# A change to a kernel

A Trainium2 kernel in raw Bass. Each change is traced through the code before it is run; then its result is given, and at the end why.

## The inputs

From the reference program:

~~~python
D_MODEL = 1024
BATCH = 1
SEQ = 256
DEPTH = 2
GRID_W = 64
HEAD_DIM = 128
ATTN_WIDTH = D_MODEL
N_HEADS = ATTN_WIDTH // HEAD_DIM
N_KV_HEADS = 2
GROUP = N_HEADS // N_KV_HEADS
KV_WIDTH = N_KV_HEADS * HEAD_DIM
Q_BLOCK = 128
ROPE_THETA = 10000.0
ROPE_HALF = HEAD_DIM // 2
POOL_WINDOWS = (2, 4, 8, 16)
N_POOL_GROUPS = 4
POOL_WIDTH = D_MODEL // 2
POOL_GROUP_DIM = POOL_WIDTH // N_POOL_GROUPS
IN_COLS = ATTN_WIDTH + 2 * KV_WIDTH + POOL_WIDTH + 2 * D_MODEL
N_PEER_HEADS = 8
PEER_QUERY_DIM = 512
SUBKEY_DIM = PEER_QUERY_DIM // 2
N_KEYS = 128
N_EXPERTS = N_KEYS * N_KEYS
PEER_TOPK = 16
TOKEN_BLOCK = 128
N_ADA = 6
EPS = 1e-6
CTX_LEN = 256
N_HEADS_2 = 16
HEAD_DIM_2 = D_MODEL // N_HEADS_2
D_FF = 2816
N_MIXERS = 2
NA_KH_MAX = 8
NA_KW = 16
NA_QC = 16
NA_KBW = 2 * NA_KW
CONV_W = 3
ROPE_BASE = 10000.0
N_MOD = 9
N_NA_LAYERS = (DEPTH + N_MIXERS - 1) // N_MIXERS
N_CONV_LAYERS = DEPTH // N_MIXERS
DN_ALPHA = (2.0 * DEPTH) ** 0.25
LN_EPS = 1e-6
def setup_inputs(seed=0):
    out = dict(first_inputs(seed))
    for name, value in second_inputs(seed + 1).items():
        if name != "x":
            out[name + "_2"] = value
    return out
def setup_inputs(seed=0):
    import zlib
    import numpy as np
    out = dict(_drawn_inputs(seed))
    spreads = {}
    factors = {'ada_b': 3.935,
     'norm_mix_w': 3.745,
     'q_norm_w': 8.0,
     'k_norm_w': 8.0,
     'pool_scale': 4.09,
     'norm_ffn_w': 2.795,
     'ctx_2': 200.0,
     'ada_b_2': 4.44,
     'na_rpb_2': 64.0,
     'c_ctx_2': 8.0}
    for name, (base, spread) in spreads.items():
        noise = np.random.default_rng([zlib.crc32(name.encode()), seed]).standard_normal(out[name].shape)
        drawn = base * np.exp(spread * noise) if base else spread * noise
        out[name] = jnp.asarray(drawn.astype(out[name].dtype))
    for name, factor in factors.items():
        out[name] = (out[name] * factor).astype(out[name].dtype)
    return out
~~~

## The kernel

This version passes the check below. Parts that the changes do not touch are left out, as marked.

~~~python
from collections import namedtuple
import numpy as np
import concourse.bass as bass
from concourse import mybir
from concourse.alu_op_type import AluOpType as ALU
F32 = mybir.dt.float32
F32R = mybir.dt.float32r
U32 = mybir.dt.uint32
ACT = mybir.ActivationFunctionType
AX = mybir.AxisListType
P = 128
D = 1024
KT = D // P
T = 256
TT = T // P
DEPTH = 2
GRID_W = 64
EPS = 1e-6
HEADS, KV_HEADS, HEAD_DIM = 8, 2, 128
# ... lines 20 to 27 left out
FF_TILES = 22
ROWS = T // GRID_W
NA_KW = 16
RPB_H, RPB_W = 15, 31
# ... lines 32 to 39 stand in the diff
POOL_MIX_AFTER = 28
UNIT = 1024
HALF = UNIT // 2
EARLY_COLUMNS = 7
FOLDED_BESIDE_VALUES = (range(4, 119, 5), range(4, 88, 6))
MIXED_FOLDS = [("fold2", n // 3) if n % 3 == 2 else ("fold1.1", n - n // 3) for n in range(21)] + \
              [("fold1.1", 14), ("fold1.1", 15)]
COEFFICIENTS_AT = (120, 92)
Stage = namedtuple("Stage", "name units split source q s r g")
def folds_after():
    out = {}
    def put(stage, units, name, columns):
        assert len(units) == len(columns), (stage, len(units), len(columns))
        for k, column in zip(units, columns):
            out[stage, k] = (name, column)
# ... lines 55 to 61 stand in the diff
        put(f"query.{l}", range(3, 32, 4), name, columns[24:32])
    one = list(range(6 * KT))
    beside_layer(0, "fold1.0", one[16:48])
    beside_layer(1, "fold1.1", one[16:48])
# ... lines 66 to 68 left out
    for k, (name, column) in place_of.items():
        put("expert_v.0", (k,), name, [column])
    put("expert_v.1", FOLDED_BESIDE_VALUES[1], "fold2", two[EARLY_COLUMNS:21])
    put("ffn.0.0", rows_of((2, 3, 4) + tuple(range(10, 21))), "fold2", two[21:35])
# ... lines 73 to 81 left out
def plan():
# ... lines 83 to 85 left out
    def add(name, units, split, groups=0, source=None, skip=0):
# ... lines 87 to 107 left out
    add("ffn.0.0.x", 3 * FF_TILES, True, FF_TILES, source="ffn.0.0")
    add("kv_ctx", 16, True, 8, source="qkv_matrix", skip=8)
    add("qkv", 24, True, 16, source="qkv_matrix")
# ... lines 111 to 114 left out
    add("conv_o", KT, True)
    add("ffn.1.1", 3 * FF_TILES, True, FF_TILES)
    folds = folds_after()
    fold_at = {}
# ... lines 119 to 130 stand in the diff
            if (name, k) in folds:
# ... lines 132 to 143 stand in the diff
    ends = list(starts.values())[1:] + [len(order)]
    spans = dict(zip(starts, zip(starts.values(), ends)))
    return out, order, place, spans, folded, fold_at, placed
COLUMNS = [("final_norm", KT)]
for _l in range(DEPTH):
    COLUMNS += [(f"ada_b.{_l}", 48), (f"norm_mix.{_l}", KT), (f"norm_ffn.{_l}", KT), (f"q_norm.{_l}", 1),
# ... lines 150 to 153 left out
def operands_made():
    order = []
    for l in range(DEPTH):
        order += [(f"w_in.{l}", KT), (f"pool_o.{l}", POOL_GROUPS), (f"attn_o.{l}", KT), (f"w_out.{l}", KT),
# ... lines 158 to 168 left out
    at, out = 0, {}
# ... lines 170 to 176 left out
    at, out = 0, {}
# ... lines 178 to 189 left out
        self.at = {}
    def __call__(self, name, k=1):
        self.at[name] = self.at.get(name, 0) + k
        return self.at[name]
def build(nc, ctx, stream, columns, tables, x_in, ctx_in, rpb, c_rows, norm_rows, head_rows, h_spill, c_spill, gate_spill, out):
    stages, order, place, spans, folded_units, fold_at, _ = plan()
    fold_after = folds_after()
    made = operands_made()
# ... lines 198 to 201 left out
    def sem(name):
        return ctx.enter_context(nc.semaphore(name))
    X = sb("X", [P, KT, T])
    xhl_at = -(-nc.sbuf_base // 32) * 32
    XHL = sb("XHL", [P, KT, 2, T], F32R)
    XH, XL = XHL[:, :, 0, :], XHL[:, :, 1, :]
# ... lines 208 to 211 left out
    side = sb("side", [P, 3072])
# ... lines 213 to 217 left out
    HOT = BATCH * P
# ... lines 219 to 231 left out
    mean_d = sb("mean_d", [P, P])
    eps = sb("eps", [P, 1])
    mod1 = sb("mod1", [P, DEPTH, 48])
    mod2 = sb("mod2", [P, 72 * DEPTH + 40])
    def second_mod(l, a, b, side=0):
        at = 72 * DEPTH if side else 72 * l
        return mod2[:, at + a:at + b]
    scale = sb("scale", [P, KT])
# ... lines 240 to 243 left out
    c_kept = sb("c_kept", [P, 2, D // 2])
# ... lines 245 to 251 left out
    XT = X[:, :, :].rearrange("p k t -> p (k t)").rearrange("p (n w) -> p n w", w=D)
    CHUNKS = [(tt, half) for half in range(2) for tt in range(TT)]
    def tokens_of(c):
        tt, half = CHUNKS[c]
        return XT[:, tt, HALF * half:HALF * (half + 1)]
    def stat(at, n=1):
        return small[:, at:at + n]
    TOTAL, LOCAL, SPREAD, APART, BETWEEN, MEAN, VARIANCE, DEVIATION, INVERSE, OFFSET = (0, 4, 8, 12, 14, 16, 18, 20, 22, 24)
    bank = ctx.enter_context(nc.psum_tensor("bank", [P, 8, 512], F32))
    banks = [bank[:, i, :] for i in range(8)]
# ... lines 262 to 265 left out
    def A(at, n):
        return arena[:, at:at + n]
    def tiles(at, n, w=T):
        return arena[:, at:at + n * w].rearrange("p (n w) -> p n w", w=w)
    def spread(view, n):
        return view.unsqueeze(1).broadcast_to([P, n, view.shape[-1]])
    def column(name, k=0, n=1):
# ... lines 273 to 278 stand in the diff
    TAB1 = 23552
    PAD, S2, S4, S8, S16, PM = 25216, 26304, 27392, 28208, 28752, 29024
    MODUL, ATTNO, MERGED = 12288, 8192, 14336
    HEAD_BANKS = (4, 5, 0, 1)
# ... lines 283 to 290 left out
    QT, KTL, KTC, TMP, VNAT = 16384, 18432, 22528, 26624, 28672
# ... lines 292 to 310 left out
    def heads_of(at, tt, keys=False):
# ... lines 312 to 328 left out
    def gate_row(half):
        return arena[:, GATE_ROW + HALF * half:GATE_ROW + HALF * (half + 1)]
    def norm_row(n, which, half):
        at = NORM_ROWS[n] + D * which + HALF * half
        return arena[:, at:at + HALF]
    raw_ready = [sem(f"raw_ready{i}") for i in range(4)]
    hi_ready = sem("hi_ready")
    lo_ready = sem("lo_ready")
    halves_free = sem("halves_free")
# ... lines 338 to 344 stand in the diff
    constants_set = sem("constants_set")
    c_loaded = sem("c_loaded")
    rows_loaded = sem("rows_loaded")
# ... lines 348 to 353 left out
    c_ready = sem("c_ready")
    folded = sem("folded")
    mod_ready = sem("mod_ready")
    squares_ready = sem("squares_ready")
    stat_ready = sem("stat_ready")
    rms_ready = sem("rms_ready")
    m_ready = sem("m_ready")
    xh_ready = sem("xh_ready")
    xl_ready = sem("xl_ready")
# ... lines 363 to 369 left out
    x_done = sem("x_done")
# ... lines 371 to 456 left out
    CTX_FROM = 103
    def ctx_tile_at(j, late):
        k, rest = divmod(j - late - CTX_FROM, 3)
# ... lines 460 to 462 left out
    def sum_closed(engine, st, half):
        engine.wait_ge(halves_free, SLOTS + 2 * (st.s + st.units - 1) + half + 1)
    @block.sync
    def _(sp):
        seen = Seen()
        def released(q):
            name, k = order[q]
            if name in fold_at:
                return folded, folds_by(name, k)
            st = stages[name]
            return (lo_ready, 2 * (st.s + k) + 2) if st.split else (raw_used, st.r + k + 1)
        def load(q):
            name, k = order[q]
            source = fold_at[name] if name in fold_at else stages[name].source
            if q >= 4:
# ... lines 478 to 484 stand in the diff
        def load_values(l):
            st = stages[f"expert_v.{l}"]
            sp.wait_ge(onehots_free, 2 + BATCHES * (l + 1))
            at, end = spans[st.name]
            for j in range(KEYS):
                if j >= 4:
                    sp.wait_ge(gate_done, KEYS * l + j - 3)
                sp.wait_ge(h_stored[j % 2], 16 * (KEYS // 2 * l + j // 2 + 1))
                load_h(l, j)
                upto = place[st.name, j + 1] if j + 1 < KEYS else end
# ... lines 495 to 497 left out
        for st in stages.values():
# ... lines 499 to 507 left out
            for k in range(4 if st.units >= 4 else st.units):
                q = st.q + k
                if q >= 4:
                    sp.wait_ge(*released(q - 4))
                sp.dma_start(raw[:, q % 4, :], stream[st.source + k, :, :]).then_inc(raw_ready[q % 4], 16)
            rounds = (st.units - 4) // 4
            if rounds > 0:
                per = 8 if st.split else 4
                with sp.Fori(0, rounds) as i:
                    for b in range(4):
                        q = st.q + 4 + b
                        s, v = released(q - 4)
                        sp.wait_ge(s, v + per * i)
                        sp.dma_start(raw[:, q % 4:q % 4 + 1, :],
                                     stream[bass.ds(st.source + 4 + b + 4 * i, 1), :, :]
                                     .rearrange("a p n -> p a n")).then_inc(raw_ready[q % 4], 16)
            for k in range(4 + 4 * max(rounds, 0), st.units):
                q = st.q + k
                sp.wait_ge(*released(q - 4))
                sp.dma_start(raw[:, q % 4, :], stream[st.source + k, :, :]).then_inc(raw_ready[q % 4], 16)
        for c, (tt, half) in enumerate(CHUNKS):
            sp.wait_ge(out_ready, c + 1)
            sp.dma_start(out[:, tt, HALF * half:HALF * (half + 1)], tokens_of(c)).then_inc(stored, 16)
# ... lines 531 to 542 stand in the diff
        for n in range(2):
            pool.dma_start(c_rows_at[:, n * D:(n + 1) * D], c_rows[1 + n, :, :]).then_inc(rows_loaded, 16)
        for l in range(DEPTH):
            if l:
                pool.wait_ge(xl_ready, made["w_in.1"])
# ... lines 548 to 553 left out
            if l == 0:
                pool.wait_ge(c_ready, 2)
# ... lines 556 to 567 left out
            pool.wait_ge(halves_free, SLOTS + 2 * (U.s + KEYS))
# ... lines 569 to 573 left out
        for k in range(KT):
            if k >= 2:
                pool.wait_ge(xl_ready, made["ffn.0.0"] - KT + k - 1)
            pool.dma_start(HS[:, k % 2, :], ctx_in[:, k, :]).then_inc(ctx_staged[k % 2], 16)
        pool.wait_ge(xl_ready, made["ffn.0.0"])
# ... lines 579 to 591 left out
        for n, name in enumerate(("ffn.0.0.x", "qkv")):
            pool.wait_ge(xl_ready, made[name])
# ... lines 594 to 629 left out
    def _(act):
        seen = Seen()
        steps = Steps()
        raws = {}
        def hi(st, k, i=0, per=0):
            s, q = st.s + k, place[st.name, k]
            for half in range(2):
                if half == 0:
                    act.wait_ge(raw_ready[q % 4], 16 * (q // 4 + 1) + 4 * per * i)
                n = 2 * s + half
                act.wait_ge(halves_free, n + 1 + 2 * per * i)
                act.activation(wh[:, n % 4, :], raw[:, q % 4, HALF * half:HALF * (half + 1)],
                               ACT.Copy).then_inc(hi_ready, 1)
# ... lines 643 to 648 left out
        def group_done(st, k, i=0, per=0):
            act.wait_ge(halves_free, SLOTS + 2 * (st.s + k + 1) + 2 * per * i)
        def product(st, evacuate=None, a=0, b=None, then=None, opened=False, both=False):
            b = st.units if b is None else b
            def take(k, i, per):
                if evacuate is not None:
                    group_done(st, k, i, per)
                    bank = banks[OPENED + k] if opened and k < 2 else banks[4 + (st.g + k) % 2]
                    evacuate(k + per * i, bank, 2 + st.g + k + 1 + per * i)
            def step(k, i, per):
                hi(st, k + 1, i, per)
                take(k, i, per)
            if opened:
                hi(st, 2)
                take(0, 0, 0)
                take(1, 0, 0)
                a = 2
            count = b - a - (b == st.units)
            rounds = count // 4 if count >= 8 and st.name not in mixed_stages else 0
            if rounds:
                with act.Fori(0, rounds) as i:
                    for k in range(a, a + 4):
                        step(k, i, 4)
            for k in range(a + 4 * rounds, a + count):
                step(k, 0, 0)
            if b == st.units:
                if then is not None:
                    hi(then, 0)
                if both:
                    hi(then, 1)
                take(b - 1, 0, 0)
# ... lines 680 to 684 left out
        def to_arena(at, func=ACT.Copy, scale=1.0):
# ... lines 686 to 689 left out
        def pairs(st, nin, func, hooks=None, then=None, opened=False):
# ... lines 691 to 745 left out
        def operand(ks, source, shift=None, pair=first_pair):
            for k in ks:
                act.wait_ge(m_ready, seen("m_ready"))
                if shift is None:
                    act.activation(pair[0][:, k, :], source[:, k, :], ACT.Copy).then_inc(xh_ready, 1)
                else:
                    act.activation(pair[0][:, k, :], source[:, k, :], ACT.Identity, bias=shift(k)).then_inc(xh_ready, 1)
        def squares(view, sq, semaphore, name):
            for k in range(KT):
                if name is not None:
                    act.wait_ge(semaphore, seen(name))
                act.activation(A(sq + k * T, T), view[:, k, :], ACT.Square).then_inc(squares_ready, 1)
        def root(bank, dst):
            act.wait_ge(stat_ready, seen("stat_ready"))
            act.activation(dst, bank, ACT.Sqrt, bias=eps[:, 0:1]).then_inc(rms_ready, 1)
        def take_table(func):
            act.activation(small[:, UNREAD:UNREAD + 1], eps[:, 0:1], func)
        def token_root(bank, func, dst, updates=0):
            if updates:
                act.wait_ge(view_ready, 1 + KT * updates)
            root(bank[:, 0:T], dst)
            take_table(func)
        def copy_sum(st):
            for half in range(2):
                sum_closed(act, st, half)
                act.activation(token_sums[:, 0, HALF * half:HALF * (half + 1)], banks[half][:, :],
# ... lines 772 to 798 stand in the diff
                act.wait_ge(head_sums, 6 * l + n)
                act.activation(A(HEAD_ROOTS + at, width), A(SQUARE_SUMS + at, width), ACT.Sqrt, bias=eps[:, 0:1],
                               scale=1.0 / HEAD_DIM).then_inc(head_rms, 1)
            def normed_heads(tt, heads):
                for h in heads:
                    source = banks[6 + tt][:, (h - HEADS) * P:(h - HEADS + 1) * P] if h >= HEADS else \
# ... lines 805 to 815 stand in the diff
            normed_heads(0, range(0, 4))
            product(st, None, 11, 12)
            normed_heads(0, range(4, 8))
            group_done(st, ROW_UNITS - 1)
            for tt in range(TT):
                square_heads(tt, banks[6 + tt], D, KV_HEADS * HEAD_DIM)
            for tt in range(TT):
                act.activation(A(VN, 2 * T).rearrange("p (g n w) -> p g n w", g=KV_HEADS, w=P)[:, :, tt, :],
                               banks[6 + tt][:, T:2 * T].rearrange("p (g w) -> p g w", w=P),
                               ACT.Copy).then_inc(first_values, 1)
# ... lines 826 to 835 left out
            if l == 0:
                act.wait_ge(rows_loaded, 32)
                act.activation(c_rows_at, c_rows_at, ACT.Silu).then_inc(c_ready, 1)
            po = stages[f"pool_o.{l}"]
            product(st, to_arena(PROJ, ACT.Sigmoid), 16, 25)
            for c in range(5):
                act.wait_ge(head_turned, 5 * l + c + 1)
                act.activation(A(ROPED + 512 * c, 512), banks[TURN_BANKS[c]][:, :], ACT.Copy).then_inc(roped, 1)
# ... lines 844 to 850 left out
            def exps(h):
# ... lines 852 to 854 left out
                for qb in range(TT):
                    if hh >= 2:
                        act.wait_ge(transposed, hh - 1)
                    act.activation(A(PR + (h % 2) * 512 + qb * T, T), banks[HEAD_BANKS[h % 4]][:, qb * T:(qb + 1) * T],
                                   ACT.Exp, bias=small[:, o + 2 + qb:o + 3 + qb], scale=softmax_scale,
                                   accum_out=small[:, o + 4 + qb:o + 5 + qb]).then_inc(exp_done, 1)
# ... lines 861 to 914 left out
            for u in range(KEYS):
# ... lines 916 to 922 left out
                for b in batches_of(u):
                    act.wait_ge(unweighted_ready, first + b + 1)
                    act.wait_ge(onehots_free, first + b + 1)
                    for n, part in weighed_by_scalar(b):
                        t = BATCH * b + n
                        last = act.activation(by_weight[b % 2][:, n, part, :], unweighted[:, n * P:(n + 1) * P], ACT.Copy,
                                              scale=weight_parts[part][:, t:t + 1])
# ... lines 930 to 959 left out
        ctx_tiles, modul, rms = tiles(CTX, KT), tiles(TMP, KT), A(RMS2, T)
# ... lines 961 to 971 left out
        def token_statistics(n):
            for c in range(len(CHUNKS)):
                act.wait_ge(local_mean, len(CHUNKS) * n + c + 1)
                act.activation(A(SQUARED + HALF * c, HALF), tokens_of(c), ACT.Square, bias=stat(LOCAL + c),
                               accum_out=stat(SPREAD + c)).then_inc(spread_ready, 1)
            act.wait_ge(variance_ready, n + 1)
            act.activation(stat(DEVIATION, TT), stat(VARIANCE, TT), ACT.Sqrt, bias=eps[:, 0:1],
                           scale=1.0 / D).then_inc(deviation_ready, 1)
        def boundary(n):
            token_statistics(n)
            act.wait_ge(inverse_ready, n + 1)
            part = XT[:, 0, T:D]
# ... lines 984 to 993 left out
            for k in (2, 3):
                act.activation(modul[:, k, :], turned_tile(n, k), ACT.Identity, bias=coef[:, 1, k:k + 1],
                               scale=coef[:, 0, k:k + 1]).then_inc(moved_here, 1)
# ... lines 997 to 1017 left out
        st = stages["kv_ctx"]
# ... lines 1019 to 1031 left out
        product(st, None, 15, 16, then=stages["qkv"])
        values(st, 2)
        st = stages["qkv"]
        product(st, to_arena(QT), 0, 16)
        product(st, None, 16, 24, then=stages["na_o"])
        values(st, 0)
        before = DEPTH * HEADS
        def exps2(n):
# ... lines 1040 to 1043 left out
            for i in range(2):
                act.activation(A(PR2 + (n % 2) * 1024 + i * 512, 512), banks[PAIR_BANKS[n % 2] + i][:, :], ACT.Exp,
                               bias=small[:, o + 2 + i:o + 3 + i], scale=1.0,
# ... lines 1047 to 1077 left out
        st = stages["conv_o"]
# ... lines 1079 to 1091 left out
    def _(dve):
        seen = Seen()
        steps = Steps()
        tt_op = dve.tensor_tensor
        MUL, ADD, SUB = ALU.mult, ALU.add, ALU.subtract
        def step(ins):
            ins.then_inc(dve_step, steps.one())
        def settle():
            dve.wait_ge(dve_step, steps.n)
        def lo(st, k, i=0, per=0):
            s, q = st.s + k, place[st.name, k]
            for half in range(2):
                n = 2 * s + half
                dve.wait_ge(hi_ready, n + 1 + 2 * per * i)
                tt_op(wl[:, n % 4, :], raw[:, q % 4, HALF * half:HALF * (half + 1)], wh[:, n % 4, :].bitcast(F32),
                      SUB).then_inc(lo_ready, 1)
            if (st.name, k) in fold_after and not st.name.startswith("expert_v"):
                fold(st.name, *fold_after[st.name, k])
        def fold_context(host, n):
# ... lines 1111 to 1113 left out
            unit = raw[:, q % 4, :].rearrange("p (n w) -> p n w", w=D // 2)
            dve.scalar_tensor_tensor(unread_experts[:, :, :], unit, 1.0, c_context[:, :, :], MUL, MUL, accum_out=second_mod(0, n, n + 1, 1))
        def fold(host, name, n):
            q = place[name, n]
            if name == "fold2":
                l, at = divmod(n, 72)
                dst = second_mod(l, at, at + 1)
                c, loaded, count = ((c_query, query_c_loaded, 16) if host == "query.1" else
                                    (c_experts[:, :, :], experts_c_loaded, 32 * (int(host[-1]) + 1)) if host.startswith("expert_v") else
                                    (c_ffn, ffn_c_loaded, 16))
                dve.wait_ge(loaded, count)
            else:
                c, dst = c_kept[:, :, :], mod1[:, int(name[-1]), n:n + 1]
                dve.wait_ge(c_ready, 1)
                if host.startswith("expert_v"):
                    dve.wait_ge(kept_c_loaded, 16)
            dve.wait_ge(raw_ready[q % 4], 16 * (q // 4 + 1))
            unit = raw[:, q % 4, :].rearrange("p (n w) -> p n w", w=D // 2)
            if name == "fold2" and n < 40 and not host.startswith("expert_v"):
                dve.wait_ge(context_c_loaded, 16)
                dve.scalar_tensor_tensor(unread_ffn, unit, 1.0, c_kept[:, :, :], MUL, MUL,
                                         accum_out=second_mod(0, n, n + 1, 1))
            dve.scalar_tensor_tensor(unit, unit, 1.0, c, MUL, MUL, accum_out=dst).then_inc(folded, 1)
# ... lines 1137 to 1141 left out
        def group_done(st, k, i=0, per=0):
            dve.wait_ge(halves_free, SLOTS + 2 * (st.s + k + 1) + 2 * per * i)
        def product(st, evacuate=None, a=0, b=None, then=None, opened=False):
            b = st.units if b is None else b
            def take(k, i, per):
                if evacuate is not None:
                    group_done(st, k, i, per)
                    bank = banks[OPENED + k] if opened and k < 2 else banks[4 + (st.g + k) % 2]
                    evacuate(k + per * i, bank)
            def one(k, i, per):
                lo(st, k + 1, i, per)
                take(k, i, per)
            if opened:
                lo(st, 2)
                take(0, 0, 0)
                take(1, 0, 0)
                a = 2
            count = b - a - (b == st.units)
            rounds = count // 4 if count >= 8 and st.name not in mixed_stages else 0
            if rounds:
                with dve.Fori(0, rounds) as i:
                    for k in range(a, a + 4):
                        one(k, i, 4)
            for k in range(a + 4 * rounds, a + count):
                one(k, 0, 0)
            if b == st.units:
                if then is not None:
                    lo(then, 0)
                take(b - 1, 0, 0)
        def summed(at):
            def evacuate(k, bank):
                dve.wait_ge(parts_copied, seen("parts_copied"))
                part = arena[:, bass.ds(at + k * T, T)]
# ... lines 1175 to 1181 left out
        def pairs(st, nin, combine, hooks=None, then=None, opened=False):
# ... lines 1183 to 1249 left out
        def rest(ks, source, shift=None, pair=first_pair):
            for k in ks:
                dve.wait_ge(xh_ready, seen("xh_ready"))
                high = pair[0][:, k, :].bitcast(F32)
                if shift is None:
                    tt_op(pair[1][:, k, :], source[:, k, :], high, SUB).then_inc(xl_ready, 1)
                else:
                    dve.scalar_tensor_tensor(pair[1][:, k, :], source[:, k, :], shift(k), high, ADD,
                                             SUB).then_inc(xl_ready, 1)
        def scaled(ks, src, dst, factor, over=None):
            for k in ks:
                if over is None:
                    ins = dve.tensor_scalar(dst[:, k, :], src[:, k, :], factor(k), None, MUL)
                else:
                    ins = dve.scalar_tensor_tensor(dst[:, k, :], src[:, k, :], factor(k), over, MUL, MUL)
                ins.then_inc(m_ready, 1)
        def operand(src, dst, factor, shift, over=None, pair=first_pair):
            scaled((0, 1), src, dst, factor, over)
            for k in range(KT):
                rest((k,), dst, shift, pair)
                if k + 2 < KT:
                    scaled((k + 2,), src, dst, factor, over)
        def invert(rms):
            dve.wait_ge(rms_ready, seen("rms_ready"))
            step(dve.reciprocal(rms, rms))
            settle()
        def scale_plus_one(dst, src, weight=None):
            step(dve.tensor_scalar(dst, src, 1.0, None, ADD))
            settle()
            if weight is not None:
                step(tt_op(dst, dst, weight, MUL))
                settle()
        def add_bias(l, which, a, b, sides=1):
            last = (f"fold1.{l}", b - 1) if which == 1 else ("fold2", 72 * l + b - 1)
            dve.wait_ge(folded, folds_by(*last))
            if which == 1:
                step(tt_op(mod1[:, l, a:b], mod1[:, l, a:b], column(f"ada_b.{l}", a, b - a), ADD))
            else:
                for side in range(sides):
                    view = second_mod(l, a, b, side)
                    step(tt_op(view, view, column(f"ada_b_2.{l}", a, b - a), ADD))
            settle()
        def stream_sum(st, factor, view, semaphore):
# ... lines 1293 to 1296 left out
            for k in range(KT):
                if k % 2 == 0:
                    dve.wait_ge(sum_turned, seen("sum_turned"))
                dve.scalar_tensor_tensor(view[:, k, :], turned_sum(k), factor(k), view[:, k, :], MUL,
                                         ADD).then_inc(semaphore, 1)
        def rest_of_head(k):
            dve.wait_ge(xh_ready, seen("xh_ready"))
            tt_op(XL[:, k, :], banks[6 + k % 2][:, 0:T], XH[:, k, :].bitcast(F32), SUB).then_inc(xl_ready, 1)
        def modulation(l, base, n, side):
            return second_mod(l, base + 8 * n, base + 8 * (n + 1), side)
        def operand_coefficients(l, base, side, weight, bias=None):
            step(dve.tensor_scalar(coef[:, 0, :], modulation(l, base, 1, side), 1.0, None, ADD))
            settle()
            if bias is not None:
                step(tt_op(coef[:, 1, :], column(bias, 0, KT), coef[:, 0, :], MUL))
                settle()
                step(tt_op(coef[:, 1, :], coef[:, 1, :], modulation(l, base, 0, side), ADD))
            else:
                step(dve.tensor_copy(coef[:, 1, :], modulation(l, base, 0, side)))
            if weight is not None:
                step(tt_op(coef[:, 0, :], coef[:, 0, :], column(weight, 0, KT), MUL))
            settle()
        def context_factors():
            operand_coefficients(0, 0, 1, None)
        X_ = X[:, :, :]
        for l in range(DEPTH):
            shift1, scale1, gate1 = (lambda k, a=a: mod1[:, l, a + k:a + k + 1] for a in (0, 8, 16))
# ... lines 1324 to 1353 stand in the diff
                weights = A(HEAD_WEIGHTS + which * HEAD_DIM, HEAD_DIM)
                step(tt_op(tiles(to, TT, P), tiles(TAB1, TT, P), spread(weights, TT), MUL))
            def weighted_sin(to, which):
# ... lines 1357 to 1362 left out
            def square_sums(tt, half, keys=False):
                if keys:
                    dve.wait_ge(head_squares, 6 * l + 4 + tt + 1)
                    dve.reduce_sum(A(SQUARE_SUMS + TT * HEADS + KV_HEADS * tt, KV_HEADS),
                                   heads_of(SQ, tt, True).rearrange("p (h w) -> p h w", w=P), AX.X).then_inc(head_sums, 1)
                else:
                    dve.wait_ge(head_squares, 6 * l + 2 * tt + half + 1)
                    dve.reduce_sum(A(SQUARE_SUMS + HEADS * tt + 4 * half, 4),
                                   heads_of(SQ, tt)[:, HALF * half:HALF * (half + 1)].rearrange("p (h w) -> p h w", w=P),
                                   AX.X).then_inc(head_sums, 1)
            def invert_heads(at, width):
                dve.wait_ge(head_rms, seen("head_rms"))
# ... lines 1375 to 1388 left out
            def rotate(tt, keys=False):
                settle()
                tt_op(heads_of(ROT, tt, keys), heads_of(SQ, tt, keys), heads_of(QW, tt, keys), ADD).then_inc(rotated, 1)
            pad, s2, s4 = tiles(PAD, 4, PADW), tiles(S2, 4, PADW), tiles(S4, 3, PADW)
            s8, s16, pm = tiles(S8, 2, PADW), tiles(S16, 1, PADW), tiles(PM, 4)
# ... lines 1394 to 1406 stand in the diff
            square_sums(1, 1)
            product(st, None, 9, 10)
            invert_heads(0, TT * HEADS)
# ... lines 1410 to 1756 left out
        ctx_tiles, modul, rms = tiles(CTX, KT), tiles(TMP, KT), A(RMS2, T)
        factor, shift = (lambda k: coef[:, 0, k:k + 1]), (lambda k: coef[:, 1, k:k + 1])
        def stream_coefficients(weight, bias=None):
# ... lines 1760 to 1833 left out
        st = stages["kv_ctx"]
# ... lines 1835 to 1850 left out
        st = stages["qkv"]
# ... lines 1852 to 1870 left out
        before = DEPTH * HEADS
# ... lines 1872 to 2010 left out
        def ffn(name, l, which, n, then, after=None):
# ... lines 2012 to 2030 left out
        st = stages["conv_in"]
        cu, conv = tiles(CU, KT, T + 2), tiles(CT, KT)
        b_gate, c_gate, hv = tiles(CONV, KT), tiles(CONV + 8 * T, KT), tiles(CONV + 16 * T, KT)
        product(st, None, 0, 4, opened=True)
# ... lines 2035 to 2101 left out
    def _(pe):
        seen = Seen()
# ... lines 2104 to 2124 left out
        def merged_passes(out, n, a, b, pair, kt):
            high, both = pair[0][:, kt, :], pair[2][:, kt, :]
# ... lines 2127 to 2160 left out
        def product(st, a=0, b=None, pair=first_pair, opened=False, merged=False):
# ... lines 2162 to 2200 left out
        def token_rows(st, k, i, per, j, first, final, by_tokens=False):
# ... lines 2202 to 2213 left out
        def query_rows(st):
            for k in range(KT):
                pe.wait_ge(xl_ready, made[st.name] - KT + k + 1)
                for half in range(2):
                    n = 2 * (st.s + k) + half
                    pe.wait_ge(lo_ready, n + 1)
                    for tt in range(TT):
                        out, at = banks[2 * tt + half][:, :], slice(tt * P, (tt + 1) * P)
                        pe.matmul(out, XH[:, k, at], wh[:, n % 4, :], start=k == 0, stop=False)
                        pe.matmul(out, XH[:, k, at], wl[:, n % 4, :], start=False, stop=False)
                        last = pe.matmul(out, XL[:, k, at], wh[:, n % 4, :], start=False, stop=k == KT - 1)
                    last.then_inc(halves_free, 1)
# ... lines 2226 to 2248 left out
        def pairs(st, nin, hooks=None, pair=first_pair, before_acc=None, opened=False):
# ... lines 2250 to 2306 left out
        def column_mean(view, bank, semaphore, name):
            for k in range(KT):
                pe.wait_ge(semaphore, seen(name))
                last = pe.matmul(bank[:, 0:T], mean_d[:, :], view[:, k, :], start=k == 0, stop=k == KT - 1)
            last.then_inc(stat_ready, 1)
        def keep_busy(n, bank):
            for _ in range(n):
# ... lines 2314 to 2328 stand in the diff
            for c in range(5):
                for h in (2 * c, 2 * c + 1):
                    for tt in range(TT):
# ... lines 2332 to 2349 left out
            def begin_projection(kt):
                st = stages[f"attn_o.{l}"]
                n = 2 * st.s + kt // 4
                if kt == 0:
                    pe.wait_ge(exp_done, 2 * HEADS * l + 2 * (HEADS - 3))
                    pe.wait_ge(lo_ready, 2 * st.s + 2)
                for k in (kt, kt + 1):
                    pe.wait_ge(xl_ready, made[st.name] - HEADS + k + 1)
                    last = three(banks[4 + st.g % 2][:, 0:T], n, P * (k % 4), P * (k % 4 + 1), first_pair[0][:, k, :],
                                 first_pair[1][:, k, :], k == 0, k == KT - 1)
                if kt % 4 == 2:
                    last.then_inc(halves_free, 1)
# ... lines 2362 to 2471 left out
        ctx_tiles, X_ = tiles(CTX, KT), X[:, :, :]
# ... lines 2473 to 2482 left out
        st = stages["kv_ctx"]
# ... lines 2484 to 2494 left out
        st = stages["qkv"]
# ... lines 2496 to 2512 left out
        before = DEPTH * HEADS
        def scores2(n):
            t, qb = divmod(n, 2)
            at = t * T
            for keys, k_at in enumerate((KTL, KTC)):
                for i in range(2):
                    part = slice(64 * i, 64 * i + 64)
# ... lines 2520 to 2594 left out
        for tt in range(TT):
# ... lines 2596 to 2615 left out
    at, n = table_places()
    out = np.zeros((P, n), np.float32)
    def put(name, value):
        a, w = at[name]
        out[:, a:a + w] = value
# ... lines 2621 to 2627 left out
        half = d // (2 * quarter)
# ... lines 2629 to 2664 left out
    stages, _, _, _, _, fold_at, placed = plan()
    stream = np.empty((placed, P, UNIT), np.float32)
    def put(name, units):
        at = stages[name].source
        stream[at:at + len(units)] = units
# ... lines 2670 to 2698 left out
    at = stages["qkv"].source + 2 * KT
# ... lines 2700 to 2705 left out
    at, n = column_places()
    out = np.empty((P, n), np.float32)
    def put(name, v):
        a, w = at[name]
        out[:, a:a + w] = np.asarray(v).reshape(w, P).T
# ... lines 2711 to 2757 left out
~~~

## The check

Each version is built for the chip and then run in the instruction-level simulator with its race detector on. The run must end, and the outputs must be finite and agree with the reference within bounds. A version can fail by a data race, a semaphore race, a deadlock, NaN or inf, wrong values, a read of memory that it has not written, or a refusal by the build. The simulator fills memory that was never written with NaN and refuses most reads of bytes that still belong to an earlier tile. The race detector takes semaphore waits and drains, with what follows from them, as order. Queue order serves between TensorE's matmuls and transposes, except in the row-tile case below; on another engine it does not order a compute instruction's write after an earlier compute instruction's read, whatever the distance. It also counts as data races, when nothing orders them, two engines on one PSUM bank and 32-partition quadrant, reads included; two matmuls from different row tiles of one tiling mode into one bank and quadrant; and two Pool instructions in which different Q7 cores both read or both write the same 16 partitions, the cores being counted from each operand's start partition. A wait on an engine's compute instruction covers its earlier compute instructions. Most reads of SBUF or PSUM bytes last written under another tensor's name are refused, padding included.

## Change 1, to the kernel above

~~~diff
--- before.py
+++ after.py
@@ -32,8 +32,7 @@
 ALPHA = (2.0 * DEPTH) ** 0.25
 MASKED = -1e30
 FIRST_FOLDS = 16
-INVERSE_AFTER = 8
-WARM_FROM = 13
+EARLY_FOLDS = 5
 BATCH = 4
 TURN_AT, GATES_FROM = 57, 60
 EXP_AT = (26, 53)
@@ -55,7 +54,10 @@
     def rows_of(js):
         return [4 + 3 * j for j in js]
     def beside_layer(l, name, columns):
-        put(f"w_in.{l}", (2, 3, 4, 6, 7, 8, 10, 11, 12, 14, 16, 18, 20, 23, 25, 30), name, columns[0:16])
+        if l:
+            put("w_in.1", (2, 3, 4, 6, 7, 8, 10, 11, 12, 14, 16, 18, 20, 23, 25, 30), name, columns[0:16])
+        else:
+            put("w_in.0", (8, 10, 11, 12, 14, 16, 18, 20, 23, 25, 30), name, columns[EARLY_FOLDS:16])
         put(f"pool_o.{l}", range(1, POOL_GROUPS), name, columns[16:19])
         put(f"attn_o.{l}", (2,), name, columns[19:20])
         put(f"w_out.{l}", (1, 3, 5, 6), name, columns[20:24])
@@ -119,12 +121,11 @@
     for name, units in (("fold1.0", 48), ("fold1.1", 48), ("fold2", 72 * DEPTH)):
         fold_at[name] = placed
         placed += units
-    order = [("fold1.0", k) for k in range(FIRST_FOLDS)]
-    order += [("w_in.0", k) for k in range(2)]
+    order = [("fold1.0", FIRST_FOLDS + k) for k in range(EARLY_FOLDS)]
     starts = {}
     for name, units, split, source, groups in rows:
         starts[name] = len(order)
-        for k in range(2 if name == "w_in.0" else 0, units):
+        for k in range(KT if name == "w_in.0" else 0, units):
             if name.startswith("pool_mix"):
                 continue
             order.append((name, k))
@@ -132,12 +133,13 @@
                 order.append(folds[name, k])
             if name.startswith("w_in") and k == POOL_MIX_AFTER:
                 order.append((f"pool_mix.{name[-1]}", 0))
-    folded = [unit for unit in order if unit[0].startswith("fold")]
+    folded = [("fold1.0", k + KT * side) for k in range(KT) for side in range(2)]
+    folded += [unit for unit in order if unit[0].startswith("fold")]
     place = {unit: q for q, unit in enumerate(order)}
     out, s, r, g = {}, 0, 0, 0
     for name, units, split, source, groups in rows:
         before = ROW_UNITS if name.startswith("w_in") else 0
-        out[name] = Stage(name, units, split, source, place[name, 0], s, r, g - before)
+        out[name] = Stage(name, units, split, source, place[name, KT if name == "w_in.0" else 0], s, r, g - before)
         s += units * split
         r += units * (not split)
         g += groups
@@ -273,6 +275,11 @@
         at = col_at[name][0]
         return cols[:, at + k:at + k + n]
     gates = arena[:, :].rearrange("p (t j) -> p t j", j=KEYS)
+    FIRST_COLUMNS_AT = [UNIT * n for n in range(8)] + [14336 + UNIT * n for n in range(4)] + \
+                       [18944 + UNIT * n for n in range(4)]
+    PLAIN_AT = (10240, 11264) + tuple(25600 + UNIT * n for n in range(6))
+    def first_column(k, side):
+        return A(FIRST_COLUMNS_AT[2 * k + side], UNIT)
     PROJ, SQ, QW, ROT, ROPED, RMS = 0, 8192, 10752, 13312, 15872, 18432
     POOLX = 18944
     VN, PR, PT = 20992, 21504, 22528
@@ -338,7 +345,11 @@
     raw_used = sem("raw_used")
     group_free = sem("group_free")
     prepared = sem("prepared")
-    x_loaded = sem("x_loaded")
+    x_loaded = [sem(f"x_loaded{i}") for i in range(2)]
+    pair_loaded = [sem(f"pair_loaded{k}") for k in range(KT)]
+    plain_loaded = [sem(f"plain_loaded{k}") for k in range(KT)]
+    plain_ready = sem("plain_ready")
+    plain_used = sem("plain_used")
     tables_loaded = sem("tables_loaded")
     bias_loaded = sem("bias_loaded")
     stored = sem("stored")
@@ -478,7 +489,21 @@
                 sp.wait_ge(*released(q - 4))
             sp.dma_start(raw[:, q % 4, :], stream[source + k, :, :]).then_inc(raw_ready[q % 4], 16)
         sp.dma_start(c_kept[:, :, :], c_rows[0, :, :].rearrange("p (n w) -> p n w", w=D // 2)).then_inc(c_loaded, 16)
-        for q in range(FIRST_FOLDS + 2):
+        for half in range(2):
+            part = slice(KT // 2 * half, KT // 2 * (half + 1))
+            sp.dma_start(X[:, part, :], x_in[:, part, :]).then_inc(x_loaded[half], 16)
+        def load_pair(k):
+            for side in range(2):
+                sp.dma_start(first_column(k, side), stream[fold_at["fold1.0"] + k + KT * side, :, :])\
+                    .then_inc(pair_loaded[k], 16)
+        def load_plain(k):
+            sp.dma_start(A(PLAIN_AT[k], UNIT), stream[stages["w_in.0"].source + k, :, :]).then_inc(plain_loaded[k], 16)
+        load_pair(0)
+        for k in range(1, KT):
+            load_pair(k)
+            load_plain(k - 1)
+        load_plain(KT - 1)
+        for q in range(EARLY_FOLDS):
             load(q)
         def load_h(l, j):
             sp.dma_start(HV[:, j % 4, :], h_spill[j, :, :]).then_inc(h_loaded[j % 4], 16)
@@ -531,12 +556,11 @@
         sp.wait_ge(stored, 16 * len(CHUNKS))
     @block.gpsimd
     def _(pool):
-        pool.dma_start(X[:, :, :], x_in).then_inc(x_loaded, 16)
+        pool.memset(mean_d[:, :], 1.0 / D).then_inc(constants_set, 1)
+        pool.memset(eps[:, :], EPS).then_inc(constants_set, 1)
         pool.dma_start(cols[:, :], columns).then_inc(prepared, 16)
         pool.dma_start(ident[:, :], tables[:, tab_at["ident"][0]:tab_at["ident"][0] + P]).then_inc(prepared, 16)
         pool.dma_start(iota[:, :], tables[:, tab_at["iota"][0]:tab_at["iota"][0] + P]).then_inc(prepared, 16)
-        pool.memset(mean_d[:, :], 1.0 / D).then_inc(constants_set, 1)
-        pool.memset(eps[:, :], EPS).then_inc(constants_set, 1)
         at1, _ = tab_at["cos1"]
         at2, _ = tab_at["cos2"]
         pool.wait_ge(folded, FIRST_FOLDS)
@@ -772,27 +796,35 @@
                                ACT.Copy).then_inc(sum_copied[0], 1)
         act.wait_ge(c_loaded, 16)
         act.activation(c_kept[:, :, :], c_kept[:, :, :], ACT.Silu).then_inc(c_ready, 1)
-        act.wait_ge(prepared, 48)
+        act.sem_inc(hi_ready, 2 * KT)
         act.wait_ge(constants_set, 2)
         rms = A(RMS, T)
         modul = tiles(MODUL, KT)
-        act.wait_ge(x_loaded, 16)
         for l in range(DEPTH):
+            st = stages[f"w_in.{l}"]
             if l == 0:
                 take_table(ACT.Sqrt)
-            squares(X, SQ, *((x_done, "x_done") if l else (None, None)))
-            root(banks[6][:, 0:T], rms)
-            st = stages[f"w_in.{l}"]
-            if l == 0:
-                hi(st, 0)
+                for half in range(2):
+                    act.wait_ge(x_loaded[half], 16)
+                    for k in range(KT // 2 * half, KT // 2 * (half + 1)):
+                        act.activation(A(SQ + k * T, T), X[:, k, :], ACT.Square).then_inc(squares_ready, 1)
+                root(banks[6][:, 0:T], rms)
+                for k in range(KT):
+                    act.wait_ge(m_ready, seen("m_ready"))
+                    act.activation(modul[:, k, :], modul[:, k, :], ACT.Identity, bias=mod1[:, 0, k:k + 1])\
+                        .then_inc(plain_ready, 1)
+                    act.wait_ge(plain_ready, k + 1)
+                    act.activation(XH[:, k, :], modul[:, k, :], ACT.Copy).then_inc(xh_ready, 1)
+                hi(st, 8)
+                hi(st, 9)
+                act.wait_ge(prepared, 48)
             else:
+                squares(X, SQ, x_done, "x_done")
+                root(banks[6][:, 0:T], rms)
                 act.wait_ge(folded, folds_by(*MIXED_FOLDS[-1]))
-            operand((0,), modul, lambda k: mod1[:, l, k:k + 1])
-            if l == 0:
-                hi(st, 1)
-            operand(range(1, KT), modul, lambda k: mod1[:, l, k:k + 1])
-            hi(st, 2)
-            product(st, None, 2, 8)
+                operand(range(KT), modul, lambda k: mod1[:, l, k:k + 1])
+                hi(st, 2)
+                product(st, None, 2, 8)
             def square_heads(tt, bank, at, n):
                 act.activation(A(SQ + tt * TOKEN_HEADS + at, n), bank[:, 0:n], ACT.Square).then_inc(head_squares, 1)
             def root_heads(n, at, width):
@@ -805,11 +837,14 @@
                         banks[2 * tt + h // 4][:, (h % 4) * P:(h % 4 + 1) * P]
                     act.activation(A(PROJ + tt * TOKEN_HEADS + h * P, P), source, ACT.Copy,
                                    scale=head_column(HEAD_INVERSES, tt, h)).then_inc(heads_normed, 1)
-            group_done(st, KT - 1)
+            if l:
+                group_done(st, KT - 1)
+            else:
+                act.wait_ge(plain_used, KT)
             for tt in range(TT):
                 for half in range(2):
                     square_heads(tt, banks[2 * tt + half], HALF * half, HALF)
-            product(st, None, 8, 10)
+            product(st, None, 8 if l else 9, 10)
             root_heads(4, 0, TT * HEADS)
             product(st, None, 10, 11)
             act.wait_ge(head_inverse, 2 * l + 1)
@@ -1324,30 +1359,51 @@
             shift2, _, _ = (lambda k, a=a: mod1[:, l, a + k:a + k + 1] for a in (24, 32, 40))
             modul = tiles(MODUL, KT)
             factor = lambda k: scale[:, k:k + 1]
+            st = stages[f"w_in.{l}"]
             if l == 0:
-                for n in range(FIRST_FOLDS):
-                    fold("start", "fold1.0", n)
-                    if n == INVERSE_AFTER:
-                        invert(A(RMS, T))
+                def first_fold(k, side):
+                    if side == 0:
+                        dve.wait_ge(pair_loaded[k], 32)
+                    unit = first_column(k, side).rearrange("p (n w) -> p n w", w=D // 2)
+                    at = k + KT * side
+                    dve.scalar_tensor_tensor(unit, unit, 1.0, c_kept[:, :, :], MUL, MUL,
+                                             accum_out=mod1[:, 0, at:at + 1]).then_inc(folded, 1)
+                def first_factors(a, b):
+                    dve.wait_ge(folded, 2 * b)
+                    both = mod1[:, 0, 0:2 * KT].rearrange("p (s k) -> p s k", s=2)[:, :, a:b]
+                    bias = column("ada_b.0", 0, 2 * KT).rearrange("p (s k) -> p s k", s=2)[:, :, a:b]
+                    step(tt_op(both, both, bias, ADD))
+                    settle()
+                    step(dve.scalar_tensor_tensor(scale[:, a:b], mod1[:, 0, KT + a:KT + b], 1.0,
+                                                  column("norm_mix.0", a, b - a), ADD, MUL))
+                    settle()
+                dve.sem_inc(lo_ready, 2 * KT)
+                dve.wait_ge(c_ready, 1)
+                first_fold(0, 0)
+                first_fold(0, 1)
+                first_fold(1, 0)
+                invert(A(RMS, T))
+                first_fold(1, 1)
                 dve.wait_ge(prepared, 48)
-                add_bias(0, 1, 0, 16)
-                scale_plus_one(scale[:, :], mod1[:, l, 8:16], column(f"norm_mix.{l}", 0, KT))
-                scaled((0,), X_, modul, factor, A(RMS, T))
-                lo(stages["w_in.0"], 0)
-                rest((0,), modul, shift1)
-                scaled((1, 2), X_, modul, factor, A(RMS, T))
-                lo(stages["w_in.0"], 1)
-                for k in range(1, KT):
-                    rest((k,), modul, shift1)
-                    if k + 2 < KT:
-                        scaled((k + 2,), X_, modul, factor, A(RMS, T))
+                for k in range(0, KT, 2):
+                    if k:
+                        for n in range(4):
+                            first_fold(k + n // 2, n % 2)
+                    first_factors(k, k + 2)
+                    scaled((k, k + 1), X_, modul, factor, A(RMS, T))
+                    if k:
+                        rest((k - 2, k - 1), modul)
+                rest((KT - 2, KT - 1), modul)
+                product(st, None, 7, 8)
+                for n in range(EARLY_FOLDS):
+                    fold("w_in.0", "fold1.0", FIRST_FOLDS + n)
+                product(st, None, 8, 9)
             else:
-                lo(stages["w_in.1"], 1)
+                lo(st, 1)
                 invert(A(RMS, T))
                 operand(X_, modul, factor, shift1, A(RMS, T))
-            st = stages[f"w_in.{l}"]
-            lo(st, 2)
-            product(st, None, 2, 5)
+                lo(st, 2)
+                product(st, None, 2, 5)
             dve.wait_ge(tables_loaded, 16 * (l + 1))
             dve.wait_ge(head_rows_loaded, 16 * (l + 1))
             def weighted_cos(to, which):
@@ -1394,13 +1450,19 @@
             u = tiles(PROJ + 12 * T, 4)
             weighted_cos(COS_Q, 0)
             weighted_cos(COS_K, 1)
-            product(st, None, 5, 6)
+            if l:
+                product(st, None, 5, 6)
             weighted_sin(SIN_Q, 0)
-            product(st, None, 6, 7)
+            if l:
+                product(st, None, 6, 7)
             weighted_sin(SIN_K, 1)
-            product(st, None, 7, 8)
+            if l:
+                product(st, None, 7, 8)
+            else:
+                dve.wait_ge(plain_used, KT)
             step(dve.memset(A(PAD, 4 * PADW), 0.0))
-            product(st, None, 8, 9)
+            if l:
+                product(st, None, 8, 9)
             square_sums(0, 0)
             square_sums(0, 1)
             square_sums(1, 0)
@@ -2314,15 +2376,31 @@
                 pe.matmul(bank[:, 0:P], mean_d[:, :], mean_d[:, :], start=True, stop=True)
         def mean_square(sq, bank):
             column_mean(tiles(sq, KT), bank, squares_ready, "squares_ready")
-        pe.wait_ge(prepared, 48)
+        def plain_rows():
+            for k in range(KT):
+                pe.wait_ge(plain_loaded[k], 16)
+                pe.wait_ge(plain_ready, k + 1)
+                for half in range(2):
+                    for tt in range(TT):
+                        last = pe.matmul(banks[2 * tt + half][:, :], A(MODUL + T * k + P * tt, P),
+                                         A(PLAIN_AT[k] + HALF * half, HALF), start=k == 0, stop=k == KT - 1)
+                last.then_inc(plain_used, 1)
+        pe.sem_inc(halves_free, 2 * KT)
         pe.wait_ge(constants_set, 2)
+        keep_busy(8, banks[0])
         for l in range(DEPTH):
             mean_square(SQ, banks[6])
+            st = stages[f"w_in.{l}"]
             if l == 0:
-                pe.wait_ge(folded, WARM_FROM)
-            keep_busy(14 if l else 12, banks[0])
-            st = stages[f"w_in.{l}"]
-            query_rows(st)
+                keep_busy(10, banks[0])
+                pe.wait_ge(folded, 4)
+                keep_busy(8, banks[0])
+                plain_rows()
+                pe.wait_ge(prepared, 48)
+                pe.wait_ge(xl_ready, made["w_in.0"])
+            else:
+                keep_busy(14, banks[0])
+                query_rows(st)
             key_rows(st)
             product(st, ROW_UNITS, 24)
             pe.wait_ge(rotated, 4 * (l + 1))
~~~

### Trace

1. Hunks in order.
- Constants: `INVERSE_AFTER` and `WARM_FROM` go, `EARLY_FOLDS = 5` comes.
- `beside_layer`: layer 0 hosts 11 folds beside `w_in.0`, from unit 8 on.
- `plan`: `order` opens with five `fold1.0` units, 16 to 20; `w_in.0` units 0 to 7 leave the raw ring; `folded` opens with 16 units in pairs; the stage's `q` comes from unit 8.
- Arena: `FIRST_COLUMNS_AT`, `PLAIN_AT`.
- Semaphores: `x_loaded` becomes two, with new `pair_loaded`, `plain_loaded`, `plain_ready`, `plain_used`.
- sync: X in halves, column pairs and plain units into arena, then `load(q)` for q 0 to 4.
- gpsimd: memsets move first, the X load leaves.
- scalar: `sem_inc(hi_ready, 16)`, squares by halves, shift in place, copies to XH, `hi(st, 8)`, `hi(st, 9)`.
- vector: `first_fold`, `first_factors`, `sem_inc(lo_ready, 16)`, new order of folds and products; later products only for l = 1.
- tensor: `sem_inc(halves_free, 16)`, `plain_rows`, changed busy matmuls.

2. Fold counts. Layer 0 has `one[16:48]`, 32 columns. The old list took columns[0:16]. The new one takes columns[5:16], 11 entries, and its unit list 8, 10, 11, 12, 14, 16, 18, 20, 23, 25, 30 also has 11. The `put` assertion holds. Columns[0:5] are units 16 to 20, exactly the new head of `order`. Every fold is named once.

3. Ring positions. `order[0..4]` = fold1.0 16..20. `starts["w_in.0"]` = 5, so (w_in.0, 8) is q = 5. Unit 8 hosts columns[5], fold 21, at q = 6; (w_in.0, 9) is q = 7. Raw slots are q % 4: q 4 uses slot 0, q 5 slot 1, q 6 slot 2, q 7 slot 3.

4. Arena overlaps. First columns cover 0..8191, 14336..18431 and 18944..23039. SQ holds 8192..10239, plain units 10240..12287 and 25600..31743, MODUL 12288..14335, RMS 18432..18687. None meet. TAB1 starts at 23552, beyond 23039. PAD at 25216 can reach the plain units at 25600, but its memset stands after `dve.wait_ge(plain_used, KT)`, and the last matmul of each unit carries that increment.

5. Does the vector engine read anything unloaded in the first folds? Pair k waits `pair_loaded[k]` at 32, both DMAs of 16 on that semaphore, so the full sum is required. c_kept is covered by `c_ready`. X is read by `scaled` after `invert`, whose `rms_ready` follows both `x_loaded` waits on the scalar engine. The columns are read after `prepared` 48. These are all ordered.

6. Modul chain. The vector engine writes modul k and raises `m_ready`; the scalar engine shifts it in place and raises `plain_ready`, waits k + 1, and writes XH. `rest((k - 2, k - 1), modul)` waits `xh_ready`. The bias mod1 was settled in `first_factors` before `scaled`, so the shift value is final. PE waits `plain_loaded[k]` and `plain_ready`. First trip k = 0 waits folded 2·2 = 4 in `first_factors(0, 2)`, all four folds being issued before it; last trip waits 16. No stall here.

7. Half numbering. For unit 8, n = 16 and 17. With the 16 added, the vector wait `hi_ready` >= 17 is met only by the scalar engine's first real `hi` half. The slot wait for n = 16 is halves_free >= 17, which the added 16 and the initial credit of SLOTS (set in lines left out) should meet. The numbering agrees.

8. The moved folds. After `rest((KT - 2, KT - 1), modul)` the vector engine runs:
`product(st, None, 7, 8)`
then `for n in range(EARLY_FOLDS): fold("w_in.0", "fold1.0", FIRST_FOLDS + n)`
then `product(st, None, 8, 9)`.
In the first product, a = 7, b = 8, count = 1, rounds = 0, and `one(7, 0, 0)` calls `lo(st, 8)`. That takes `dve.wait_ge(hi_ready, 17)` before any of the folds 16 to 20. At this point `folded` stands at 16. Who lets hi_ready reach 17?

9. Scalar side. `hi(st, 8)`, half 0, has q = 5 and waits `raw_ready[1]` >= 16 * (5 // 4 + 1) = 32. Slot 1 gets 16 from q = 1; the second 16 is the load of q = 5.

10. Sync side. `for q in range(EARLY_FOLDS): load(q)` issues q 0 to 3 freely. q = 4 first waits `released(0)`. `order[0]` is ("fold1.0", 16), in `fold_at`, so the wait is `folded, folds_by("fold1.0", 16)`. In the new `folded` list it stands at index 16, after the 16 paired ones, so the count is 17. The body of `folds_by` is left out, but its use as a count is fixed by the waits on `folded`. q = 5 would further need `released(1)`, count 18.

11. Can `folded` pass 16 otherwise? Its increments are in `fold` and `first_fold`, both on the vector queue. The one that the `folded` list counts as 17th is `fold(... FIRST_FOLDS + 0)`, behind `lo(st, 8)`. The Trainium skill gives the VectorE queue as strict FIFO, so it cannot overtake the wait. Even the fold 21 inside `lo(st, 8)` comes after both halves' waits on hi_ready.
The cycle is therefore: vector waits hi_ready 17; scalar waits raw_ready[1] 32; sync waits folded 17; vector must give that. No schedule avoids it.

12. Does another engine break it? gpsimd passes `folded` 16 and goes on with table loads, but never loads a raw unit. PE finishes `plain_rows`, then needs lo_ready beyond 16 in `key_rows`, and stops too. `raw_ready[1]` is raised only by sync loads.

13. Faults met earlier? Early busy matmuls and `plain_rows` both write banks 0 to 3 from TensorE only; bank 6 is passed by `stat_ready`. The first plain matmul into each bank has start=True, so the busy results do not remain. Fp32 matmuls of 128 by 512 fill one bank each. `first_column` and `mod1` accesses are legal SBUF operands. Nothing in the printed lines before the stall is unordered.

14. Weighing. The one certain fault is the ring cycle at q = 4 and q = 5, present on every schedule, because `lo(st, 8)` precedes the five folds that free the raw slots. Values after that point are never reached. The forecast is a run that stops in the start of layer 0 with vector, scalar and sync waiting on each other.

Verdict before the run: it deadlocks (chance of passing: 3 in 100).

### Result

The version deadlocked.

~~~text
DeadlockException: Deadlock detected!
simulate(): machine quiescent with 42 timeline(s) still parked — deadlock:
  core 0 I-13648: parked on SemWait { wait: SyncWait { sync_type: semaphore, id: 104, ant_name: Some("hi_ready"), wait_mode: sem_ge_imm, wait_value: Some(17), wait_reg: None }, receive_overhead_ns: 7 }
  core 0 I-25099: parked on SemWait { wait: SyncWait { sync_type: semaphore, id: 105, ant_name: Some("lo_ready"), wait_mode: sem_ge_imm, wait_value: Some(17), wait_reg: None }, receive_overhead_ns: 29 }
~~~

## Trying a fix

Step 11 of the trace found it: the message's `hi_ready` 17 is the vector wait in `lo(st, 8)`, and its `lo_ready` 17 is the tensor wait of step 12. The repair must put folds 16 to 20 ahead of `product(st, None, 7, 8)`.

~~~diff
--- before.py
+++ after.py
@@ -1395,7 +1395,7 @@
                         rest((k - 2, k - 1), modul)
                 rest((KT - 2, KT - 1), modul)
-                product(st, None, 7, 8)
                 for n in range(EARLY_FOLDS):
                     fold("w_in.0", "fold1.0", FIRST_FOLDS + n)
+                product(st, None, 7, 8)
                 product(st, None, 8, 9)
             else:
~~~

Folds 16 to 20 now need only `c_ready` and the loads of q 0 to 4, so `folded` reaches 21 and frees q = 5 to 8. Unit 8, fold 21 and unit 9 then arrive in ring order, and the count order still matches `folded`. The patch adds no buffer or count. The main risk is a fault hidden until now: an arena overlap in left-out offsets, such as the weighted tables against plain units. Chance of passing: 83 in 100.

The patched version passed the check.

The pass bears out the cycle of step 11. With this `order`, folds 16 and 17 must come before `lo(st, 8)` so that q = 5 can load, and fold 18 must come before fold 21, which stands inside it. Folds 19 and 20 must come before fold 21 too, because `released` counts the folds in the order of `order`. The patch cures the fault, though it was not run on a chip. The change stands except its order: `lo(st, 8)` no longer runs ahead of folds 16 to 20. The "must" of the try holds for this `order` only: unit 8 and fold 21, which `lo(st, 8)` also issues, could both be put ahead of those folds in `order` instead (not run). Unit 8 alone would not do, since fold 21 would still wait for a load behind those folds. That the tensor engine waits in `key_rows` rests on a body left out.

## Why change 1 failed

In a ring of slots that is loaded in order, a consumer's wait for a position can end only if no release that the loads up to that position need is ordered after that wait. This comes from the code's waits, with the Trainium skill's strict FIFO for VectorE. The skill lists unsatisfiable semaphore waits as a cause of hangs, so a chip would hang too (not run).

Before the change, the 16 folds headed `order` and were also issued before `lo(stages["w_in.0"], 0)`.

The trace in hindsight. The verdict was right, and steps 8 to 11 decided it.

Step 13 is false in "Early busy matmuls and `plain_rows` both write banks 0 to 3": the busy matmuls write only `banks[0]`; `plain_rows` writes 0 to 3. Nothing depended on it.

Step 12's "PE ... needs lo_ready beyond 16 in `key_rows`" rested on a body left out; the printed message fits it. Step 7 took the SLOTS credit, and step 10 `folds_by`, from lines left out. The pass of the patched version, which keeps the arena layout and the early chain, supports steps 4 to 6 in the simulator.

To carry over. When units are reordered or moved out of a ring of slots, lay the loader's order beside the consumer's program order, and check that no release which the load of position q or an earlier load needs comes only after a wait for q, whether in that consumer or in another engine that waits on it.
